# A change to a kernel

A Trainium2 kernel in raw Bass. Each change is traced through the code before it is run; then its result is given, and at the end why.

## The inputs

From the reference program:

~~~python
D_MODEL = 1024
BATCH = 1
SEQ = 256
DEPTH = 1
GRID_W = 64
CTX_LEN = 256
N_MIXERS = 2
M_HEADS = 4
M_DV = D_MODEL // M_HEADS
M_DK = M_DV // 2
M_CHUNK = 128
M_PROJ = 2 * M_HEADS * M_DK + 2 * M_HEADS * M_DV + 4 * M_HEADS
F_GROUPS = 8
F_GROUP_DIM = D_MODEL // F_GROUPS
FFN_DIM = 2816
CONV_W = 3
EPS = 1e-6
PLE_DIM = 256
MIX_WIDTH = D_MODEL
GDN_WIDTH = D_MODEL // 2
GDN_HEAD_DIM = 128
GDN_HEADS = GDN_WIDTH // GDN_HEAD_DIM
FOX_WIDTH = MIX_WIDTH - GDN_WIDTH
FOX_HEAD_DIM = 64
FOX_HEADS = FOX_WIDTH // FOX_HEAD_DIM
CONV_WIDTH = 4
CHUNK = 64
Q_BLOCK = 128
D_FF = -(-8 * D_MODEL // (3 * 256)) * 256
IN_SIZES = [3 * GDN_WIDTH, GDN_WIDTH, GDN_HEADS, GDN_HEADS, 3 * FOX_WIDTH, FOX_HEADS]
D_IN = sum(IN_SIZES)
IN_SPLITS = [sum(IN_SIZES[:i + 1]) for i in range(len(IN_SIZES) - 1)]
_drawn_inputs = setup_inputs
def setup_inputs(seed=0):
    out = dict(first_inputs(seed))
    for name, value in second_inputs(seed + 1).items():
        if name != "x":
            out[name + "_2"] = value
    return out
def setup_inputs(seed=0):
    import zlib
    import numpy as np
    out = dict(_drawn_inputs(seed))
    spreads = {}
    factors = {'ffn_conv_b': 6.832, 'ple_norm_w_2': 4.374}
    for name, (base, spread) in spreads.items():
        noise = np.random.default_rng([zlib.crc32(name.encode()), seed]).standard_normal(out[name].shape)
        drawn = base * np.exp(spread * noise) if base else spread * noise
        out[name] = __import__('jax').numpy.asarray(drawn.astype(out[name].dtype))
    for name, factor in factors.items():
        out[name] = (out[name] * factor).astype(out[name].dtype)
    return out
~~~

## The kernel

This version passes the check below. Parts that the changes do not touch are left out, as marked.

~~~python
from contextlib import ExitStack
import concourse.bass as bass
from concourse import mybir
F32 = mybir.dt.float32
F32R = mybir.dt.float32r
ALU = mybir.AluOpType
ACT = mybir.ActivationFunctionType
AX_X = mybir.AxisListType.X
P = 128
T = 256
TT = T // P
D = 1024
KD = D // P
ADA_BANKS = (0, 1, 4, 4)
MOD_COL = 256
CTX_BANKS = (2, 3, 5, 6)
CTX_ORDER = (2, 3, 0, 1)
NB = 512
EPS = 1e-6
RING = 3
GROUP = 2048
MH, DK, DV = 4, 128, 256
FF = 2816
KF = FF // P
PAIRS = KF // 2
ROUND = 3
ROUNDS = PAIRS // ROUND
GRID_W = 64
# ... lines 29 to 31 left out
FH, FD = 8, 64
# ... lines 33 to 39 stand in the diff
def plan_groups(I):
    groups, split, at = [], [], {}
    def add(w, k0, nk, c0, ncol, consumer="split"):
        if consumer == "split":
            split.append(len(groups))
        groups.append((w[k0 * P:(k0 + nk) * P, c0:c0 + ncol].rearrange("(k p) n -> p k n", p=P), nk, ncol, consumer))
    def block(name, w, c0, nk=KD, ada_after=()):
# ... lines 47 to 58 left out
        for _ in range(count):
# ... lines 60 to 79 left out
        tiles("up", I["ffn_up_w"][0], FF + 2 * j * P)
        tiles("up", I["ffn_up_w"][0], 2 * j * P)
# ... lines 82 to 84 left out
        tiles("gdn", w_in, 2 * j * P)
# ... lines 86 to 95 left out
    for j in range(PAIRS):
        tiles("gate_up", I["w_gate_up_2"][0], 2 * j * P)
# ... lines 98 to 105 stand in the diff
def two_blocks(nc, I, out):
    groups, split, at = plan_groups(I)
# ... lines 108 to 110 left out
    with ExitStack() as ctx:
        sems = {}
        def S(name):
            if name not in sems:
                sems[name] = ctx.enter_context(nc.semaphore(name))
            return sems[name]
        FAMILY = {
            "ss": (("norm1", 4), ("head", 8), ("post1", 8), ("post2", 8), ("gdn", 8), ("norm4", 4), ("norm5", 4),
# ... lines 119 to 125 stand in the diff
        for kind in ("conv_mid", "conv_done", "silu_ready", "act_hi_ready", "act_lo"):
# ... lines 127 to 130 left out
        SS = {"norm1": 0, "head": 4, "post1": 12, "norm2": 16, "post2": 20, "norm3": 24, "l2": 28, "gdn": 44,
              "norm4": 52, "norm5": 56, "final": 60}
        def base(kind, name):
            before = 0
            for stage, n in FAMILY[kind]:
                if stage == name:
                    return before
                before += n
        def sb(scope, name, shape, dt=F32):
            return scope.enter_context(nc.sbuf_tensor(name, shape, dt))
        ps = ctx.enter_context(nc.psum_tensor("ps", [P, 8, NB], F32))
        raw = sb(ctx, "raw", [P, RING, GROUP])
        w_hi = sb(ctx, "w_hi", [P, RING, GROUP], F32R)
        w_lo = sb(ctx, "w_lo", [P, RING, GROUP], F32R)
        x = sb(ctx, "x", [P, TT, D])
        full = sb(ctx, "full", [P, KD, T])
        yg = full[:].rearrange("p k t -> p (k t)").rearrange("p (t n) -> p t n", t=TT)
        h_hi = sb(ctx, "h_hi", [P, KD, T], F32R)
        h_lo = sb(ctx, "h_lo", [P, KD, T], F32R)
# ... lines 150 to 155 left out
        diag = sb(ctx, "diag", [P, 2 * TT, P])
# ... lines 157 to 160 left out
        for name, src in VEC:
# ... lines 162 to 165 left out
        cols_row = sb(ctx, "cols", [P, n_col + 2])
# ... lines 167 to 181 stand in the diff
        with ExitStack() as b1:
            gp = sb(b1, "gp", [P, 2, D])
            gp1, gp2 = gp[:, 0], gp[:, 1]
# ... lines 185 to 187 left out
            with ExitStack() as mx:
# ... lines 189 to 222 left out
                k_ctx = sb(mx, "k_ctx", [P, TT, NB])
# ... lines 224 to 229 stand in the diff
                sp1 = sb(mx, "sp1", [P, 2 * TT * 2, MH])
                b_col = sb(mx, "b_col", [P, TT * 2, MH])
                u_col = sb(mx, "u_col", [P, TT * 2, MH])
# ... lines 233 to 245 stand in the diff
            inv = r5f[:, 0:1024].rearrange("p (a i) -> p a i", i=P)
# ... lines 247 to 268 left out
            r6 = sb(b2, "r6", [P, 4, 3 * P])
# ... lines 270 to 285 left out
        with ExitStack() as b3:
            act2_hi = sb(b3, "act2_hi", [P, KF, T], F32R)
# ... lines 288 to 297 stand in the diff
        raw_in = [S(f"raw_in{i}") for i in range(RING)]
        hi_ready, lo_ready, group_used = S("hi_ready"), S("lo_ready"), S("group_used")
        ada1_used, ada2_used = S("ada1_used"), S("ada2_used")
        ada1_in = [S(f"ada1_in{i}") for i in range(len(ada_home))]
        def raw_view(g):
            _, nk, ncol, _ = groups[g]
            return raw[:, g % RING, :nk * ncol].rearrange("p (k n) -> p k n", k=nk)
        def part_view(part, s):
            _, nk, ncol, _ = groups[split[s]]
# ... lines 307 to 312 stand in the diff
            with eng.Fori(0, ROUNDS) as r:
# ... lines 314 to 319 left out
            def link(ins):
                count[0] += 1
                ins.then_inc(S(name), 1)
                eng.wait_ge(S(name), count[0])
# ... lines 324 to 326 left out
        def _(sp):
            sp.dma_start(c_rows[0:KD, :], I["c"][0].rearrange("(k p) -> k p", p=P)).then_inc(S("c_in"), 16)
            def load(g):
                if g >= RING:
                    old = g - RING
                    consumer = groups[old][3]
                    if consumer == "ada2":
                        sp.wait_ge(ada2_used, ada2.index(old) + 1)
                    else:
                        sp.wait_ge(lo_ready, split.index(old) + 1)
                sp.dma_start(raw_view(g), groups[g][0]).then_inc(raw_in[g % RING], 16)
# ... lines 338 to 393 left out
                pool.tensor_tensor(rstd[:, c0:c0 + n], s, mhalf[:, 0:n], ALU.pow).then_inc(S("rstd"), 1)
# ... lines 395 to 460 left out
            def post_norm(post, norm):
                for t in range(TT):
                    pool.wait_ge(S("ss"), base("ss", post) + 3 * (t + 1))
                    rms_scale(post, SS[post] + t, 1, halves=True)
                    pool.wait_ge(S("ss"), base("ss", post) + 3 * (t + 1) + 2)
                    rms_scale(norm, SS[norm] + t, 1, halves=True)
# ... lines 467 to 522 left out
        def _(act):
            s_next = [0]
            def hi_until(n):
                while s_next[0] < min(n, n_split):
                    s = s_next[0]
                    raw_arrived(act, split[s])
                    if s >= RING:
                        act.wait_ge(group_used, s - RING + 1)
                    act.copy(part_view(w_hi, s), raw_view(split[s])).then_inc(hi_ready, 1)
                    s_next[0] += 1
# ... lines 533 to 537 left out
            def load(dst, src, sem_name):
                act.dma_start(dst, src).then_inc(S(sem_name), 16)
            n_sums = [0]
            def sum_sq(src, c, width=D):
                n_sums[0] += 1
                act.activation(junk[:, 0:src.shape[-1]], src, ACT.Square, scale=width ** -0.5, accum_out=ss[:, c:c + 1]).then_inc(S("ss"), 1)
                act.wait_ge(S("ss"), n_sums[0])
# ... lines 545 to 560 stand in the diff
                hi_until(done + 2)
            def hi_T(name, banks, scale, shift=None, pairs=range(KD // 2)):
                for i in pairs:
                    act.wait_ge(S("tr"), base("tr", name) + i + 1)
                    for k in (2 * i, 2 * i + 1):
                        src = ps[:, banks[i], k % 2 * T:(k % 2 + 1) * T]
                        if shift is None:
                            ins = act.activation(h_hi[:, k, :], src, ACT.Copy, scale=scale(k))
                        else:
                            ins = act.activation(h_hi[:, k, :], src, ACT.Identity, scale=scale(k), bias=shift(k))
                        ins.then_inc(S("hi"), 1)
# ... lines 572 to 708 left out
            for h in range(MH):
                head_squares(h)
                if h == 1:
                    act.wait_ge(S("ada_sum"), 2)
                    act.copy(mod_sums, ps[:, 2, :]).then_inc(S("mods_out"), 1)
                    act.wait_ge(S("mods_out"), 3)
                    for j in range(4):
                        load(mod_rows[4 * j:4 * j + 4, :], mod_sums[32 * j:32 * j + 1, :].rearrange("o (k p) -> o k p", p=P), "small_in")
# ... lines 717 to 724 stand in the diff
                j = ROUND * r + u
                act.wait_ge(group_used, U0 + 2 * j + 1)
# ... lines 727 to 733 stand in the diff
                act.activation(cv[:, u], cv[:, u], ACT.Silu).then_inc(S("silu_ready"), 1)
                hi_ahead(U0 + 4, r, u)
                act.wait_ge(S("act_full"), ROUND + j + 1)
# ... lines 737 to 743 stand in the diff
            load(wsm[:, :, 8:16], I["w_in_2"][0][:, f0:f0 + FH].rearrange("(k p) n -> p k n", p=P), "small_in")
            load(gprm[:, 0:4], I["dt_bias_2"][0].partition_broadcast(P), "small_in")
# ... lines 746 to 751 stand in the diff
            act.copy(wg_parts[:, :, 0:16], wsm[:]).then_inc(S("wg_hi"), 1)
            def gdn_mid(j, ahead=True):
                s = at["gdn"][j]
# ... lines 755 to 761 stand in the diff
            def gdn_silu(j):
                for f in (2 * j, 2 * j + 1):
                    act.wait_ge(S("conv2_done"), f + 1)
                    act.activation(r5[:, f, :], r5[:, f, :], ACT.Silu).then_inc(S("conv2_silu"), 1)
# ... lines 766 to 773 left out
            def fsum_out(i):
                act.wait_ge(S("fsum_mm"), i + 1)
                act.activation(neg_c[:, 2 * i:2 * i + 2, :], ps[:, 7, :].rearrange("p (b t) -> p b t", b=2), ACT.Copy,
                               scale=-1.0).then_inc(S("neg_c_out"), 1)
# ... lines 778 to 789 left out
            def bank_out(dst, bank, want, func=None):
                if func is None:
                    act.copy(dst, ps[:, bank, :]).then_inc(S(want), 1)
                else:
                    act.activation(dst, ps[:, bank, :], func).then_inc(S(want), 1)
# ... lines 795 to 806 left out
            hi_until(at["gdn"][2] + 4)
# ... lines 808 to 813 stand in the diff
# ... lines 814 to 827 left out
            def v_out(t):
                g0 = at["fox_v"][0]
# ... lines 830 to 911 left out
            hi_until(at["att_out"][0] + 5)
# ... lines 913 to 919 stand in the diff
            hi_until(V0 + 3)
            def gate_up_step(r, u):
                j = ROUND * r + u
                act.wait_ge(group_used, V0 + 2 * j + 1)
                act.wait_ge(S("act_full"), base("act_full", "gate_up") + j + 1)
# ... lines 925 to 928 left out
                act.wait_ge(S("act_full"), base("act_full", "gate_up") + ROUND + j + 1)
# ... lines 930 to 946 stand in the diff
                for t in range(TT):
                    i = TT * n + t
                    if t == 1:
                        act.wait_ge(group_used, done + 2 * n)
                    elif n == 0:
                        act.wait_ge(S("ple_mm"), 1)
# ... lines 953 to 968 left out
        def _(dve):
# ... lines 970 to 990 left out
            def lo_until(n):
                while s_next[0] < min(n, n_split):
                    s = s_next[0]
                    while a_next[0] < len(ada2) and ada2[a_next[0]] < split[s]:
                        ada2_group()
                    dve.wait_ge(hi_ready, s + 1)
                    dve.tensor_tensor(part_view(w_lo, s), raw_view(split[s]), part_view(w_hi, s).bitcast(F32),
                                      ALU.subtract).then_inc(lo_ready, 1)
                    s_next[0] += 1
# ... lines 1000 to 1004 left out
            def lo_part(lo, src, hi, want):
                dve.tensor_tensor(lo, src, hi.bitcast(F32), ALU.subtract).then_inc(S(want), 1)
            def transposed(name, banks, scale, shift=None, pairs=range(KD // 2)):
                for k in range(2 * pairs.start, 2 * pairs.stop):
# ... lines 1009 to 1015 left out
                    ins.then_inc(S("hT"), 1)
            def diagonal(name, t, count):
# ... lines 1018 to 1030 stand in the diff
                    for n in range(2):
                        c = slice(n * NB, (n + 1) * NB)
                        r = SS[post] + t
# ... lines 1034 to 1046 stand in the diff
            def first_diagonals(c):
                dve.wait_ge(S("rstd"), c + 1)
                for t in (TT * c, TT * c + 1):
                    dve.tensor_scalar(diag[:, t, :], ident[:], rstd[:, t:t + 1], None, ALU.mult).then_inc(S("diag"), 1)
# ... lines 1051 to 1224 left out
                    dve.tensor_tensor(gain[:, c], gain[:, c], ps[:, bank + n, :], ALU.mult).then_inc(S("mods_out"), 1)
# ... lines 1226 to 1255 left out
            link(dve.tensor_tensor(mod2[:], ps[:, 7, 0:2 * KD], bias2, ALU.add))
# ... lines 1257 to 1267 stand in the diff
                j = ROUND * r + u
                for f in range(2):
# ... lines 1270 to 1276 stand in the diff
                    dve.scalar_tensor_tensor(rows[:, :, :-1], src[:, :, 1:], pcol("conv_w", 2 * KF + k), rows[:, :, :-1],
                                             ALU.mult, ALU.add).then_inc(S("conv_done"), 1)
# ... lines 1279 to 1285 stand in the diff
                lo_part(act_lo[:, pair, :], actf[:, u], act_hi[:, pair, :], "act_lo")
            rounds(dve, up_step)
            s_next[0] = U0 + 2 * PAIRS + 3
            lo_until(at["down"][1] + 2)
# ... lines 1290 to 1296 stand in the diff
                lo_until(at["gdn"][j] + 3)
# ... lines 1298 to 1304 stand in the diff
                            link(ins)
# ... lines 1306 to 1363 left out
            def bank(b):
                return heads(ps[:, b, :])
# ... lines 1366 to 1473 left out
                    dve.tensor_tensor(x[:, t, c], x[:, t, c], ps[:, OUT_BANKS[n][t], :], ALU.add).then_inc(S("x_upd"), 1)
            for t in range(TT):
                diagonal("norm4", t, base("rstd", "norm4") + t + 1)
            dve.sem_inc(S("act_full"), ROUND)
# ... lines 1478 to 1480 left out
            def gate_up_step(r, u):
                j = ROUND * r + u
# ... lines 1483 to 1506 stand in the diff
                    c = slice(n * NB, (n + 1) * NB)
                    dve.wait_ge(S("sig_ready"), i + 1)
                    link(dve.tensor_tensor(pgate[:, t, c], pgate[:, t, c], sig[:, i % 2, :], ALU.mult))
                    dve.tensor_tensor(x[:, t, c], x[:, t, c], pgate[:, t, c], ALU.add).then_inc(S("x_upd"), 1)
                    dve.wait_ge(S("x_upd"), 16 + i + 1)
                    dve.tensor_tensor(pgate[:, t, c], x[:, t, c], gp3[:, c], ALU.mult).then_inc(S("gained"), 1)
# ... lines 1513 to 1519 left out
        def _(pe):
            def mm3(dst, left, right, first, last):
                (l_hi, l_lo), (r_hi, r_lo) = left, right
                pe.matmul(dst, l_hi, r_hi, start=first, stop=False)
                pe.matmul(dst, l_hi, r_lo, start=False, stop=False)
                return pe.matmul(dst, l_lo, r_hi, start=False, stop=last)
            def weights(s):
                pe.wait_ge(lo_ready, s + 1)
                return part_view(w_hi, s), part_view(w_lo, s)
            def token_group(s, g0, nk, source, ready=None):
                a_hi, a_lo, t, bank = source
                hi, lo = part_view(w_hi, s), part_view(w_lo, s)
                tok = slice(t * P, (t + 1) * P)
                k0 = 4 * (s - g0)
                for i, k in enumerate(range(k0, min(k0 + 4, nk))):
                    if ready is not None:
                        ready(k, t)
# ... lines 1537 to 1573 stand in the diff
                    if after_first is not None and s == g0:
                        after_first()
                if tail:
                    for i, source in enumerate(sources):
                        for s in (last - 1, last):
                            weights(s)
# ... lines 1580 to 1585 stand in the diff
                s, r = in_round(s, r)
                pe.wait_ge(lo_ready, s + 1 + 2 * ROUND * r)
                hi, lo = part_view(w_hi, s), part_view(w_lo, s)
                if ready is not None:
# ... lines 1590 to 1604 left out
                    ins.then_inc(group_used, 1)
                    return
                for f in range(2):
# ... lines 1608 to 1610 left out
                    for k in range(KD):
# ... lines 1612 to 1619 stand in the diff
                        ins = pe.matmul(dst, x[:, t, k * P:(k + 1) * P], diag[:, t, :], start=True, stop=True)
                        if t == TT - 1 and k % 2:
                            ins.then_inc(S("tr"), 1)
            def hT(name):
                return lambda k, t: pe.wait_ge(S("hT"), base("hT", name) + k + 1) if t == 0 else None
            def flip(dst, src):
                n = src.shape[0]
                return pe.transpose(dst, src, ident[0:n, 0:n])
            X0, X1 = (h_hi, h_lo, 0), (h_hi, h_lo, 1)
# ... lines 1629 to 1632 left out
            def ada1_group(i):
                r, half, home = i // 2, i % 2, i % len(ada_home)
# ... lines 1635 to 1876 left out
# ... lines 1877 to 1909 stand in the diff
# ... lines 1910 to 2157 left out
            for t in range(TT):
# ... lines 2159 to 2186 stand in the diff
        'w_in_2', 'conv_w_2', 'a_log_2', 'dt_bias_2', 'gdn_norm_w_2', 'fox_f_bias_2', 'w_out_2', 'ffn_norm_w_2',
# ... lines 2188 to 2203 left out
~~~

## The check

Each version is built for the chip and then run in the instruction-level simulator with its race detector on. The run must end, and the outputs must be finite and agree with the reference within bounds. A version can fail by a data race, a semaphore race, a deadlock, NaN or inf, wrong values, a read of memory that it has not written, or a refusal by the build. The simulator fills memory that was never written with NaN and refuses most reads of bytes that still belong to an earlier tile. The race detector takes semaphore waits and drains, with what follows from them, as order. Queue order serves between TensorE's matmuls and transposes, except in the row-tile case below; on another engine it does not order a compute instruction's write after an earlier compute instruction's read, whatever the distance. It also counts as data races, when nothing orders them, two engines on one PSUM bank and 32-partition quadrant, reads included; two matmuls from different row tiles of one tiling mode into one bank and quadrant; and two Pool instructions in which different Q7 cores both read or both write the same 16 partitions, the cores being counted from each operand's start partition. A wait on an engine's compute instruction covers its earlier compute instructions. Most reads of SBUF or PSUM bytes last written under another tensor's name are refused, padding included.

## Change 1, to the kernel above

~~~diff
--- before.py
+++ after.py
@@ -33,7 +33,7 @@
 PLE = 256
 LEVELS = (2, 4, 8, 16, 32, 64)
 FOX_STEPS = ((1, None), (2, None), (3, 4), (5, 6), (7, 8), (9, None))
-NORM_BANKS = {"norm2": (6, 7, 2, 3), "norm3": (2, 3, 4, 5), "norm4": (4, 5, 6, 7), "norm5": (4, 5, 6, 7)}
+NORM_BANKS = {"norm2": (6, 7, 2, 3), "norm3": (2, 3, 4, 5), "norm4": (4, 5, 6, 7),}
 TOKEN_BANKS = (4, 5, 6, 3)
 MIX_PAIRS = (2, 3, 0, 1)
 NEG = -1.0e30
@@ -98,8 +98,6 @@
         tiles("gate_up", I["w_gate_up_2"][0], FF + 2 * j * P)
     for n in range(2):
         block("down2", I["w_down_2"][0], n * NB, KF)
-    at["ple_p"] = [len(split)]
-    add(I["w_ple_proj_2"][0], 0, 2, 0, D)
     for n in range(2):
         block("ple_g", I["w_ple_gate_2"][0], n * NB)
     return groups, split, at
@@ -119,7 +117,7 @@
                    ("final", 4)),
             "rstd": (("norm1", 2), ("head", 4), ("post1", 4), ("post2", 4), ("gdn", 2), ("norm4", 2), ("norm5", 2),
                      ("final", 2)),
-            "t0_done": (("mix_out", 1), ("down", 1), ("att_out", 1), ("ple_g", 1)),
+            "t0_done": (("mix_out", 1), ("down", 1), ("att_out", 1), ("down2", 1), ("ple_g", 1)),
             "diag": (("norm1", 4), ("norm2", 2), ("norm3", 2), ("norm4", 2), ("norm5", 2)),
         }
         FAMILY["act_full"] = (("up", ROUND + PAIRS), ("gate_up", ROUND + PAIRS))
@@ -167,15 +165,15 @@
         cols, row_of = cols_row[:, 0:n_col], cols_row[:, n_col:n_col + 2]
         def pcol(name, k):
             return cols[:, bass.ds(col[name] + k, 1)]
+        mod2 = sb(ctx, "mod2", [P, 2 * KD])
         c_rows = sb(ctx, "c_rows", [2 * KD, P])
         cpad = sb(ctx, "cpad", [P, KD, 32])
         mod = sb(ctx, "mod", [P, 2 * KD, 2])
-        mod2 = sb(ctx, "mod2", [P, 2 * KD])
-        mhalf = sb(ctx, "mhalf", [P, 16])
         ss = sb(ctx, "ss", [P, 64])
         rstd = sb(ctx, "rstd", [P, 64])
         wg_parts = sb(ctx, "wg_parts", [P, KD, 32], F32R)
         gate_rows = sb(ctx, "gate_rows", [32, 2 * T])
+        mhalf = sb(ctx, "mhalf", [P, 16])
         fold = sb(ctx, "fold", [32, 16])
         junk = sb(ctx, "junk", [P, D])
         mw = sb(ctx, "mw", [64, 2, 2, T], F32R)
@@ -224,6 +222,7 @@
                 mod_sums, mod_rows = k_ctx[:, 0, :], k_ctx[0:2 * KD, 1, 0:P]
                 bias = sb(mx, "bias", [P, 2, NB])
                 wg = sb(mx, "wg", [P, KD, 16])
+                sel = sb(mx, "sel", [64, MH, P], F32R)
                 gate = sb(mx, "gate", [P, 2 * TT, 16])
                 gate_v = gate[:].rearrange("p t (d x h) -> p (t d) x h", d=2, x=2)
                 lf = sb(mx, "lf", [P, 2 * TT * 2, MH])
@@ -233,13 +232,19 @@
                 gs_col = sb(mx, "gs_col", [P, TT * 2, MH])
                 ws_col = sb(mx, "ws_col", [P, TT * 2, MH])
                 emt = sb(mx, "emt", [P, TT * 2, MH])
-                sel = sb(mx, "sel", [64, MH, P], F32R)
                 sel_f = r4[0:64, 0:MH * P].rearrange("p (h n) -> p h n", h=MH)
             with ExitStack() as fs:
                 act_hi = sb(fs, "act_hi", [P, KF, T], F32R)
                 act_lo = sb(fs, "act_lo", [P, KF, T], F32R)
                 cv = sb(fs, "cv", [P, ROUND, 2, T])
                 actf = sb(fs, "actf", [P, ROUND, 2, T])
+                p_tok = cv[:, 0]
+                pw_raw = actf[:, 0:2].rearrange("p r f t -> p (r f t)").rearrange("p (k n) -> p k n", k=2)
+                pw_hi = sb(fs, "pw_hi", [P, 2, NB], F32R)
+                pw_lo = sb(fs, "pw_lo", [P, 2, NB], F32R)
+                p_hi = sb(fs, "p_hi", [P, 2, T], F32R)
+                p_lo = sb(fs, "p_lo", [P, 2, T], F32R)
+                p_out = sb(fs, "p_out", [P, TT, NB])
         with ExitStack() as b2:
             r5 = sb(b2, "r5", [P, 12, T])
             r5f = r5[:].rearrange("p f t -> p (f t)")
@@ -288,10 +293,6 @@
             act2_lo = sb(b3, "act2_lo", [P, KF, T], F32R)
             sil = sb(b3, "sil", [P, ROUND, 2, T])
             actf2 = sb(b3, "actf2", [P, ROUND, 2, T])
-            p_tok = sb(b3, "p_tok", [P, TT, PLE])
-            pT = sb(b3, "pT", [P, 2, T])
-            p_hi = sb(b3, "p_hi", [P, 2, T], F32R)
-            p_lo = sb(b3, "p_lo", [P, 2, T], F32R)
             gp3 = sb(b3, "gp3", [P, D])
             sig = sil[:].rearrange("p r f t -> p (r f t)")[:, 0:2 * NB].rearrange("p (a n) -> p a n", a=2)
             pgate = sb(b3, "pgate", [P, TT, D])
@@ -307,6 +308,14 @@
             return part[:, s % RING, :nk * ncol].rearrange("p (k n) -> p k n", k=nk)
         def raw_arrived(eng, g, r=0):
             eng.wait_ge(raw_in[g % RING], 16 * (g // RING + 1) + 16 * (2 * ROUND // RING) * r)
+        def up_bank(u):
+            return (2 * u + 4) % 6
+        def gdn_bank(j):
+            return j % 2 if j else 6
+        def tile_bank(t, k):
+            return ps[:, 4 + 2 * t + k // 4, k % 4 * P:(k % 4 + 1) * P]
+        def p_rows(n):
+            return out[0, :, n * NB:(n + 1) * NB].rearrange("(t p) n -> p t n", p=P)
         def in_round(s, r):
             return (s + 2 * ROUND * r, 0) if isinstance(r, int) else (s, r)
         def rounds(eng, step):
@@ -545,16 +554,33 @@
             def norm_half(name, updates, i, t, n):
                 act.wait_ge(S("x_upd"), updates + i + 1)
                 sum_sq(x[:, t, n * NB:(n + 1) * NB], SS[name] + TT * n + t)
-            def post_norm(post, norm, product, bank0, updates):
+            def p_weights_hi(n):
+                act.wait_ge(S("last_in"), 48 + 16 * n)
+                if n:
+                    act.wait_ge(S("p_mm"), n)
+                act.copy(pw_hi[:], pw_raw).then_inc(S("pw_step"), 1)
+            def p_weights_in(n):
+                load(pw_raw, I["w_ple_proj_2"][0][:, n * NB:(n + 1) * NB].rearrange("(k p) n -> p k n", p=P), "last_in")
+            def p_store(n):
+                act.wait_ge(S("p_mm"), n + 1)
+                if n:
+                    act.wait_ge(S("p_stored"), 16 * n)
+                for t in range(TT):
+                    act.copy(p_out[:, t, :], ps[:, t, :]).then_inc(S("p_out"), 1)
+                act.wait_ge(S("p_out"), TT * (n + 1))
+                act.dma_start(p_rows(n), p_out[:]).then_inc(S("p_stored"), 16)
+            def post_norm(post, norm, product, banks, updates, middle):
                 for n in range(2):
                     done = at[product][n] + at[product][1] - at[product][0]
                     hi_until(done + 2 - n)
+                    if n:
+                        middle()
                     for t in range(TT):
                         if n == 1 and t == 0:
                             act.wait_ge(S("t0_done"), base("t0_done", product) + 1)
                         else:
                             act.wait_ge(group_used, done)
-                        sum_sq(ps[:, bank0 + 2 * n + t, :], SS[post] + TT * n + t)
+                        sum_sq(ps[:, banks[n] + t, :], SS[post] + TT * n + t)
                         if n == 1:
                             for half in range(2):
                                 norm_half(norm, updates, 2 * t + half, t, half)
@@ -717,8 +743,15 @@
                 if h:
                     hi_T("y1", (0, 1, 0, 1), lambda k: pcol("m_norm", k), pairs=range(h - 1, h))
             hi_T("y1", (0, 1, 0, 1), lambda k: pcol("m_norm", k), pairs=range(MH - 1, MH))
-            post_norm("post1", "norm2", "mix_out", 2, 0)
+            load(p_tok, I["p_2"][0, 0].rearrange("(t p) n -> p t n", p=P), "last_in")
+            p_weights_in(0)
+            def p_parts():
+                act.wait_ge(S("p_step"), 1)
+                act.copy(p_hi[:], ps[:, 0, :].rearrange("p (k t) -> p k t", k=2)).then_inc(S("p_step"), 1)
+                p_weights_hi(0)
+            post_norm("post1", "norm2", "mix_out", (2, 4), 0, p_parts)
             hi_T("norm2", NORM_BANKS["norm2"], scale=lambda k: mod2[:, KD + k:KD + k + 1], shift=lambda k: mod2[:, k:k + 1])
+            p_store(0)
             U0 = at["up"][0]
             hi_until(U0 + 3)
             def up_step(r, u):
@@ -727,7 +760,7 @@
                 act.wait_ge(S("act_full"), j + 1)
                 for f in range(2):
                     k = 2 * j + f
-                    act.activation(cv[:, u, f, :], ps[:, 2 * u, f * T:(f + 1) * T], ACT.Identity,
+                    act.activation(cv[:, u, f, :], ps[:, up_bank(u), f * T:(f + 1) * T], ACT.Identity,
                                    bias=pcol("conv_b", k), scale=pcol("conv_w", KF + k)).then_inc(S("conv_mid"), 1)
                 hi_ahead(U0 + 3, r, u)
                 act.wait_ge(S("conv_done"), 2 * j + 2)
@@ -737,7 +770,9 @@
                 act.copy(act_hi[:, bass.ds(2 * j, 2), :], actf[:, u]).then_inc(S("act_hi_ready"), 1)
             rounds(act, up_step)
             s_next[0] = U0 + 2 * PAIRS + 3
-            post_norm("post2", "norm3", "down", 4, 4)
+            act.wait_ge(S("act_lo"), PAIRS)
+            p_weights_in(1)
+            post_norm("post2", "norm3", "down", (2, 6), 4, lambda: p_weights_hi(1))
             load(wsm[:, :, 0:8], I["w_in_2"][0][:, 4 * GH * GD:4 * GH * GD + 2 * GH].rearrange("(k p) n -> p k n", p=P),
                  "small_in")
             f0 = 4 * GH * GD + 2 * GH + 3 * FH * FD
@@ -746,6 +781,7 @@
             load(gprm[:, 4:8], I["a_log_2"][0].partition_broadcast(P), "small_in")
             load(gprm[:, 8:16], I["fox_f_bias_2"][0].partition_broadcast(P), "small_in")
             hi_T("norm3", NORM_BANKS["norm3"], lambda k: pcol("attn_norm", k))
+            p_store(1)
             G0 = at["gdn"][0]
             hi_until(G0 + 3)
             act.wait_ge(S("small_in"), 16 * 11)
@@ -755,7 +791,7 @@
                 hi_until(s + 3)
                 act.wait_ge(group_used, s + 1)
                 for f in range(2):
-                    act.activation(r5[:, 2 * j + f, :], ps[:, j % 2, f * T:(f + 1) * T], ACT.Copy,
+                    act.activation(r5[:, 2 * j + f, :], ps[:, gdn_bank(j), f * T:(f + 1) * T], ACT.Copy,
                                    scale=pcol("conv2", 36 + 2 * j + f)).then_inc(S("conv2_mid"), 1)
                 if ahead:
                     hi_until(s + 4)
@@ -808,6 +844,7 @@
             gdn_silu(2)
             gdn_mid(3)
             gdn_silu(3)
+            act.wait_ge(S("p_stored"), 32)
             token_squares(0)
             token_squares(1)
             fsum_out(1)
@@ -913,7 +950,8 @@
             for i in range(4):
                 norm_half("norm4", 8, i, i // 2, i % 2)
             hi_until(at["att_out"][0] + 6)
-            load(p_tok[:], I["p_2"][0, 0].rearrange("(t p) n -> p t n", p=P), "last_in")
+            for n in range(2):
+                load(pgate[:, :, n * NB:(n + 1) * NB], p_rows(n), "last_in")
             load(gp3[:], I["final_norm_w_2"].partition_broadcast(P), "last_in")
             hi_T("norm4", NORM_BANKS["norm4"], lambda k: pcol("ffn_norm", k))
             V0 = at["gate_up"][0]
@@ -930,17 +968,20 @@
                 act.copy(act2_hi[:, bass.ds(2 * j, 2), :], actf2[:, u]).then_inc(S("act_hi_ready"), 1)
             rounds(act, gate_up_step)
             s_next[0] = V0 + 2 * PAIRS + 3
-            act.wait_ge(S("p_step"), 2)
-            act.copy(p_hi[:], pT[:]).then_inc(S("p_step"), 1)
-            hi_until(at["down2"][1] + 6 + 2)
-            for i in range(4):
-                norm_half("norm5", 12, i, i % 2, i // 2)
-            hi_until(at["ple_p"][0] + 3)
-            act.wait_ge(group_used, at["ple_p"][0] + 1)
-            for n in range(2):
-                for t in range(TT):
-                    bank_out(pgate[:, t, n * NB:(n + 1) * NB], 2 * n + t, "p_out")
-            hi_T("norm5", NORM_BANKS["norm5"], lambda k: pcol("ple_norm", k))
+            def tile_hi(t):
+                for k in range(KD):
+                    act.wait_ge(S("tr"), base("tr", "norm5") + 2 * t + k // 4 + 1)
+                    act.activation(h_hi[:, k, t * P:(t + 1) * P], tile_bank(t, k), ACT.Copy, scale=pcol("ple_norm", k))\
+                        .then_inc(S("hi"), 1)
+            hi_until(at["ple_g"][0] + 1)
+            for t in range(TT):
+                norm_half("norm5", 12, t, t, 0)
+            norm_half("norm5", 12, 2, 0, 1)
+            hi_until(at["ple_g"][0] + 2)
+            tile_hi(0)
+            norm_half("norm5", 12, 3, 1, 1)
+            hi_until(at["ple_g"][0] + 3)
+            tile_hi(1)
             hi_until(n_split)
             done = at["ple_g"][0] + 2
             for n in range(2):
@@ -1018,13 +1059,17 @@
                 dve.wait_ge(S("rstd"), count)
                 c = SS[name] + t
                 dve.tensor_scalar(diag[:, t, :], ident[:], rstd[:, c:c + 1], None, ALU.mult).then_inc(S("diag"), 1)
-            def post_norm(post, norm, gain, bank0):
+            def p_weights_lo(n):
+                dve.wait_ge(S("pw_step"), 2 * n + 1)
+                lo_part(pw_lo[:], pw_raw, pw_hi[:], "pw_step")
+            def post_norm(post, norm, gain, banks, middle):
                 def gained(n, t, count):
                     dve.wait_ge(S("ss"), base("ss", post) + count)
                     c = slice(n * NB, (n + 1) * NB)
-                    link(dve.tensor_tensor(yg[:, t, c], ps[:, bank0 + 2 * n + t, :], gain[:, c], ALU.mult))
+                    link(dve.tensor_tensor(yg[:, t, c], ps[:, banks[n] + t, :], gain[:, c], ALU.mult))
                 gained(0, 0, 1)
                 gained(0, 1, 2)
+                middle()
                 for t in range(TT):
                     gained(1, t, 3 * (t + 1))
                     dve.wait_ge(S("rstd"), base("rstd", post) + 2 * t + 1)
@@ -1034,13 +1079,6 @@
                         dve.scalar_tensor_tensor(x[:, t, c], yg[:, t, c], rstd[:, r:r + 1], x[:, t, c], ALU.mult, ALU.add)\
                             .then_inc(S("x_upd"), 1)
                     diagonal(norm, t, base("rstd", post) + 2 * t + 2)
-            def residual(name, nk):
-                for n in range(2):
-                    lo_until(at[name][n] + nk + 2)
-                    dve.wait_ge(group_used, at[name][n] + nk)
-                    c = slice(n * NB, (n + 1) * NB)
-                    for t in range(TT):
-                        dve.tensor_tensor(x[:, t, c], x[:, t, c], ps[:, 4 + 2 * n + t, :], ALU.add).then_inc(S("x_upd"), 1)
             def ada1_rows(n):
                 dve.wait_ge(ada1_used, 2 * n + 2)
                 dve.tensor_copy(ada_rows[:, n, :], ps[:, ADA_BANKS[n], :]).then_inc(S("ada_rows"), 1)
@@ -1257,11 +1295,15 @@
             link(dve.scalar_tensor_tensor(mod2[:, KD:], mod2[:, KD:], 1.0, cols[:, col["pre_ffn"]:col["pre_ffn"] + KD],
                                           ALU.add, ALU.mult))
             lo_until(at["mix_out"][1] + 3)
-            post_norm("post1", "norm2", gp1, 2)
+            def p_parts():
+                dve.wait_ge(S("p_step"), 2)
+                lo_part(p_lo[:], ps[:, 0, :].rearrange("p (k t) -> p k t", k=2), p_hi[:], "p_step")
+                p_weights_lo(0)
+            post_norm("post1", "norm2", gp1, (2, 4), p_parts)
             dve.sem_inc(S("act_full"), ROUND)
             transposed("norm2", NORM_BANKS["norm2"], lambda k: mod2[:, KD + k:KD + k + 1], lambda k: mod2[:, k:k + 1])
-            def up_half(u):
-                return ps[:, 2 * u + 1, :].rearrange("p (f t) -> p f t", f=2)
+            def half_of(bank):
+                return ps[:, bank, :].rearrange("p (f t) -> p f t", f=2)
             U0 = at["up"][0]
             lo_until(U0 + 3)
             def up_step(r, u):
@@ -1270,7 +1312,7 @@
                     k = 2 * j + f
                     dve.wait_ge(S("conv_mid"), 2 * j + 2)
                     rows = cv[:, u, f, :].rearrange("p (r w) -> p r w", w=GRID_W)
-                    src = ps[:, 2 * u, f * T:(f + 1) * T].rearrange("p (r w) -> p r w", w=GRID_W)
+                    src = ps[:, up_bank(u), f * T:(f + 1) * T].rearrange("p (r w) -> p r w", w=GRID_W)
                     dve.scalar_tensor_tensor(rows[:, :, 1:], src[:, :, :-1], pcol("conv_w", k), rows[:, :, 1:],
                                              ALU.mult, ALU.add).then_inc(S("conv_left"), 1)
                     dve.wait_ge(S("conv_left"), k + 1)
@@ -1279,7 +1321,7 @@
                 lo_ahead(U0 + 3, r, u)
                 dve.wait_ge(S("silu_ready"), j + 1)
                 dve.wait_ge(group_used, U0 + 2 * j + 2)
-                dve.tensor_tensor(actf[:, u], cv[:, u], up_half(u), ALU.mult).then_inc(S("act_full"), 1)
+                dve.tensor_tensor(actf[:, u], cv[:, u], half_of(up_bank(u) + 1), ALU.mult).then_inc(S("act_full"), 1)
                 lo_ahead(U0 + 4, r, u)
                 dve.wait_ge(S("act_hi_ready"), j + 1)
                 pair = bass.ds(2 * j, 2)
@@ -1290,7 +1332,7 @@
             dve.wait_ge(S("ada_sum"), 4)
             times_gate(0, gp2)
             lo_until(at["down"][1] + 6 + 1)
-            post_norm("post2", "norm3", gp2, 4)
+            post_norm("post2", "norm3", gp2, (2, 6), lambda: p_weights_lo(1))
             transposed("norm3", NORM_BANKS["norm3"], lambda k: pcol("attn_norm", k))
             G0 = at["gdn"][0]
             def gdn(j):
@@ -1298,7 +1340,7 @@
                 dve.wait_ge(S("conv2_mid"), 2 * j + 2)
                 for f in (2 * j, 2 * j + 1):
                     for back in (1, 2, 3):
-                        src = ps[:, j % 2, (f % 2) * T:(f % 2) * T + T - back]
+                        src = ps[:, gdn_bank(j), (f % 2) * T:(f % 2) * T + T - back]
                         ins = dve.scalar_tensor_tensor(r5[:, f, back:], src, pcol("conv2", 12 * (3 - back) + f),
                                                        r5[:, f, back:], ALU.mult, ALU.add)
                         if back < 3:
@@ -1483,24 +1525,39 @@
                 lo_ahead(V0 + 3, r, u)
                 dve.wait_ge(S("silu_ready"), PAIRS + j + 1)
                 dve.wait_ge(group_used, V0 + 2 * j + 2)
-                dve.tensor_tensor(actf2[:, u], sil[:, u], up_half(u), ALU.mult).then_inc(S("act_full"), 1)
+                dve.tensor_tensor(actf2[:, u], sil[:, u], half_of(2 * u + 1), ALU.mult).then_inc(S("act_full"), 1)
                 lo_ahead(V0 + 4, r, u)
                 dve.wait_ge(S("act_hi_ready"), PAIRS + j + 1)
                 pair = bass.ds(2 * j, 2)
                 lo_part(act2_lo[:, pair, :], actf2[:, u], act2_hi[:, pair, :], "act_lo")
             rounds(dve, gate_up_step)
             s_next[0] = V0 + 2 * PAIRS + 3
-            dve.wait_ge(S("p_step"), 1)
-            dve.tensor_copy(pT[:].rearrange("p k t -> p (k t)"), ps[:, 6, :]).then_inc(S("p_step"), 1)
-            dve.wait_ge(S("p_step"), 3)
-            lo_part(p_lo[:], pT[:], p_hi[:], "p_step")
-            residual("down2", 6)
-            for t in range(TT):
-                diagonal("norm5", t, base("rstd", "norm5") + t + 1)
-            transposed("norm5", NORM_BANKS["norm5"], lambda k: pcol("ple_norm", k))
+            def residual(n, t):
+                c = slice(n * NB, (n + 1) * NB)
+                dve.tensor_tensor(x[:, t, c], x[:, t, c], ps[:, 4 + 2 * n + t, :], ALU.add).then_inc(S("x_upd"), 1)
+            def tile_lo(t):
+                for k in range(KD):
+                    tok = slice(t * P, (t + 1) * P)
+                    dve.wait_ge(S("hi"), base("hi", "norm5") + t * KD + k // 4 * 4 + 4)
+                    dve.scalar_tensor_tensor(h_lo[:, k, tok], tile_bank(t, k), pcol("ple_norm", k),
+                                             h_hi[:, k, tok].bitcast(F32), ALU.mult, ALU.subtract).then_inc(S("hT"), 1)
+            lo_until(at["down2"][1] + 2)
+            dve.wait_ge(group_used, at["down2"][0] + 6)
+            residual(0, 0)
+            residual(0, 1)
+            lo_until(at["ple_g"][0] + 1)
+            dve.wait_ge(S("t0_done"), base("t0_done", "down2") + 1)
+            residual(1, 0)
+            diagonal("norm5", 0, base("rstd", "norm5") + 1)
+            lo_until(at["ple_g"][0] + 2)
+            dve.wait_ge(group_used, at["down2"][1] + 6)
+            residual(1, 1)
+            tile_lo(0)
+            diagonal("norm5", 1, base("rstd", "norm5") + 2)
+            lo_until(at["ple_g"][0] + 3)
+            tile_lo(1)
             lo_until(n_split)
-            dve.wait_ge(S("p_out"), 4)
-            dve.wait_ge(S("last_in"), 48)
+            dve.wait_ge(S("last_in"), 16 * 7)
             for n in range(2):
                 for t in range(TT):
                     i = TT * n + t
@@ -1537,37 +1594,28 @@
                     ins = mm3(ps[:, bank, :], (a_hi[:, k, tok], a_lo[:, k, tok]), (hi[:, i, :], lo[:, i, :]),
                               k == 0, k == nk - 1)
                 return ins
-            def high_parts(s, g0, sources, name):
-                hi, lo = part_view(w_hi, s), part_view(w_lo, s)
-                for i, (a_hi, _, t, bank) in enumerate(sources):
-                    for j in range(4):
-                        k = 4 * (s - g0) + j
-                        if i == 0:
-                            pe.wait_ge(S("hi"), base("hi", name) + k + 1)
-                        tok = slice(t * P, (t + 1) * P)
-                        pe.matmul(ps[:, bank, :], a_hi[:, k, tok], hi[:, j, :], start=k == 0, stop=False)
-                        pe.matmul(ps[:, bank, :], a_hi[:, k, tok], lo[:, j, :], start=False, stop=False)
-            def low_parts(s, g0, source, name):
-                _, a_lo, t, bank = source
-                hi = part_view(w_hi, s)
+            def normed_tile(s, t, bank):
+                hi, lo = weights(s)
+                tok, g0 = slice(t * P, (t + 1) * P), at["ple_g"][0]
                 for j in range(4):
                     k = 4 * (s - g0) + j
-                    pe.wait_ge(S("hT"), base("hT", name) + k + 1)
-                    ins = pe.matmul(ps[:, bank, :], a_lo[:, k, t * P:(t + 1) * P], hi[:, j, :], start=False, stop=k == KD - 1)
+                    pe.wait_ge(S("hi"), base("hi", "norm5") + t * KD + k + 1)
+                    pe.matmul(ps[:, bank, :], h_hi[:, k, tok], hi[:, j, :], start=k == 0, stop=False)
+                    pe.matmul(ps[:, bank, :], h_hi[:, k, tok], lo[:, j, :], start=False, stop=False)
+                for j in range(4):
+                    k = 4 * (s - g0) + j
+                    pe.wait_ge(S("hT"), base("hT", "norm5") + t * KD + k + 1)
+                    ins = pe.matmul(ps[:, bank, :], h_lo[:, k, tok], hi[:, j, :], start=False, stop=k == KD - 1)
                 return ins
-            def token_block(g0, sources, nk=KD, after_first=None, ready=None, free=None, done=None, tail=None,
-                            split_of=None):
+            def token_block(g0, sources, nk=KD, after_first=None, ready=None, free=None, done=None, tail=None, middle=None):
                 last = g0 + (nk + 3) // 4 - 1
                 together = range(g0, last - 1 if tail else last + 1)
                 for s in together:
                     weights(s)
-                    if split_of is not None:
-                        high_parts(s, g0, sources, split_of)
                     for i, source in enumerate(sources):
                         if free is not None and s == g0:
                             free(i)
-                        ins = (low_parts(s, g0, source, split_of) if split_of is not None else
-                               token_group(s, g0, nk, source, ready))
+                        ins = token_group(s, g0, nk, source, ready)
                         if done is not None and s == last and i < len(sources) - 1:
                             ins.then_inc(S(done), 1)
                     ins.then_inc(group_used, 1)
@@ -1580,6 +1628,8 @@
                             ins = token_group(s, g0, nk, source, ready)
                             if i == len(sources) - 1:
                                 ins.then_inc(group_used, 1)
+                                if s < last and middle is not None:
+                                    middle()
                             elif s == last:
                                 ins.then_inc(S("t0_done"), 1)
             def feature_tiles(s, bank, r=0, ready=None, between=None):
@@ -1612,8 +1662,28 @@
                         ins = mm3(ps[:, bank, f * T:(f + 1) * T], (hi[:, k, fs_], lo[:, k, fs_]),
                                   (h_hi[:, k, :], h_lo[:, k, :]), k == 0, k == KD - 1)
                 ins.then_inc(group_used, 1)
-            def transposed(name):
-                for t in range(TT):
+            def tile_turned(t):
+                pe.wait_ge(S("diag"), base("diag", "norm5") + t + 1)
+                for k in range(KD):
+                    ins = pe.matmul(tile_bank(t, k), x[:, t, k * P:(k + 1) * P], diag[:, t, :], start=True, stop=True)
+                    if k % 4 == 3:
+                        ins.then_inc(S("tr"), 1)
+            def p_product(n):
+                pe.wait_ge(S("p_step"), 3)
+                pe.wait_ge(S("pw_step"), 2 * (n + 1))
+                if n:
+                    pe.wait_ge(S("p_out"), TT)
+                    pe.wait_ge(S("mods_out"), 5)
+                for t in range(TT):
+                    for k in range(2):
+                        tok = slice(t * P, (t + 1) * P)
+                        ins = mm3(ps[:, t, :], (p_hi[:, k, tok], p_lo[:, k, tok]), (pw_hi[:, k, :], pw_lo[:, k, :]),
+                                  k == 0, k == 1)
+                ins.then_inc(S("p_mm"), 1)
+            def transposed(name, between=None):
+                for t in range(TT):
+                    if t and between is not None:
+                        between()
                     pe.wait_ge(S("diag"), base("diag", name) + t + 1)
                     for k in range(KD):
                         dst = ps[:, NORM_BANKS[name][k // 2], k % 2 * T + t * P:k % 2 * T + (t + 1) * P]
@@ -1877,33 +1947,40 @@
             pe.wait_ge(S("h_sum"), 2 * MH)
             pe.wait_ge(S("small_in"), 16 * 6)
             flip(ps[:, 7, 0:2 * KD], mod_rows).then_inc(S("ada_sum"), 1)
+            pe.wait_ge(S("last_in"), 48)
+            for k in range(2):
+                for t in range(TT):
+                    ins = flip(ps[:, 0, k * T + t * P:k * T + (t + 1) * P], p_tok[:, t, k * P:(k + 1) * P])
+            ins.then_inc(S("p_step"), 1)
             token_block(at["mix_out"][1], [(*X0, 4), (*X1, 5)], tail="t0_done")
-            def ffn(name, norm):
+            def ffn(name, norm, bank):
                 def step(r, u):
                     pe.wait_ge(S("act_full"), base("act_full", name) + ROUND * r + u + 1)
+                    if name == "up" and u == 1:
+                        pe.wait_ge(S("p_out"), TT)
                     for half in range(2):
-                        feature_tiles(at[name][2 * u + half], 2 * u + half, r, norm if u == half == 0 else None)
+                        feature_tiles(at[name][2 * u + half], bank(u) + half, r, norm if u == half == 0 else None)
                 rounds(pe, step)
-            def second(name, first, hi, lo, before_last=None, gate=None):
+            def second(name, first, hi, lo, banks, gate=None, middle=None):
                 pe.wait_ge(S("act_full"), base("act_full", first) + PAIRS + ROUND - 2)
                 for n in range(2):
-                    token_block(at[name][n], [(hi, lo, 0, 4 + 2 * n), (hi, lo, 1, 5 + 2 * n)], nk=KF,
+                    token_block(at[name][n], [(hi, lo, 0, banks[n]), (hi, lo, 1, banks[n] + 1)], nk=KF,
                                 ready=lambda k, t: pe.wait_ge(S("act_lo"), base("act_lo", first) + k // 2 + 1) if not n and not t else None,
-                                tail="t0_done" if n and name == "down" else None, after_first=gate if n else None)
-                    if n == 0 and before_last is not None:
-                        before_last()
+                                tail="t0_done" if n else None, after_first=gate if n else None, middle=middle)
             def gate2():
                 pe.wait_ge(ada2_used, len(ada2))
                 pe.wait_ge(S("act_full"), ROUND + PAIRS)
                 gate_vector(3, 0)
-            transposed("norm2")
-            ffn("up", "norm2")
-            second("down", "up", act_hi, act_lo, gate=gate2)
-            transposed("norm3")
+            transposed("norm2", lambda: p_product(0))
+            ffn("up", "norm2", up_bank)
+            second("down", "up", act_hi, act_lo, (2, 6), gate=gate2)
+            transposed("norm3", lambda: p_product(1))
             def gdn_tiles(j, between=None):
                 if j >= 2:
                     pe.wait_ge(S("conv2_done"), 2 * (j - 1))
-                feature_tiles(at["gdn"][j], j % 2, ready="norm3" if j == 0 else None, between=between)
+                elif j == 1:
+                    pe.wait_ge(S("p_out"), 2 * TT)
+                feature_tiles(at["gdn"][j], gdn_bank(j), ready="norm3" if j == 0 else None, between=between)
             def to_tokens(i, t, bank):
                 pe.wait_ge(S("conv2_silu"), 4 * i + 4)
                 for h in range(GH):
@@ -2159,28 +2236,18 @@
                 att_out(2, t)
                 att_out(3, t)
             transposed("norm4")
-            ffn("gate_up", "norm4")
-            pe.wait_ge(S("last_in"), 48)
-            for k in range(2):
-                for t in range(TT):
-                    ins = flip(ps[:, 6, k * T + t * P:k * T + (t + 1) * P], p_tok[:, t, k * P:(k + 1) * P])
-            ins.then_inc(S("p_step"), 1)
-            second("down2", "gate_up", act2_hi, act2_lo, lambda: pe.wait_ge(S("p_step"), 2))
+            ffn("gate_up", "norm4", lambda u: 2 * u)
+            second("down2", "gate_up", act2_hi, act2_lo, (4, 6), middle=lambda: tile_turned(0))
             pe.wait_ge(S("act_full"), 2 * (ROUND + PAIRS))
-            pe.wait_ge(S("p_step"), 4)
-            s = at["ple_p"][0]
-            hi, lo = weights(s)
-            for n in range(2):
-                for t in range(TT):
-                    for k in range(2):
-                        tok, c = slice(t * P, (t + 1) * P), slice(n * NB, (n + 1) * NB)
-                        ins = mm3(ps[:, 2 * n + t, :], (p_hi[:, k, tok], p_lo[:, k, tok]), (hi[:, k, c], lo[:, k, c]),
-                                  k == 0, k == 1)
-            ins.then_inc(group_used, 1)
-            pe.wait_ge(S("x_upd"), 16)
-            transposed("norm5")
-            pe.wait_ge(S("p_out"), 4)
-            token_block(at["ple_g"][0], [(*X0, 0), (*X1, 1)], split_of="norm5", done="ple_mm")
+            for t in range(TT):
+                if t:
+                    tile_turned(t)
+                for s in (at["ple_g"][0], at["ple_g"][0] + 1):
+                    ins = normed_tile(s, t, t)
+                    if t == 1:
+                        ins.then_inc(group_used, 1)
+                if t == 0:
+                    ins.then_inc(S("ple_mm"), 1)
             token_block(at["ple_g"][1], [(*X0, 2), (*X1, 3)], tail="t0_done")
 _INS = ['x', 'c', 'ctx', 'c_ctx', 'ada_w', 'ada_b', 'pre_mix_g', 'post_mix_g', 'pre_ffn_g', 'post_ffn_g', 'ffn_up_w',
         'ffn_conv_w', 'ffn_conv_b', 'ffn_down_w', 'm_in_w', 'm_in_b', 'm_norm_g', 'm_out_w', 'p_2', 'attn_norm_w_2',
~~~

### Trace

1. Hunks in order.
- norm5 leaves `NORM_BANKS`. The `ple_p` weight group goes. `t0_done` gains down2.
- `mod2`, `mhalf` and `sel` change place. `fs` gains `pw_hi`, `pw_lo`, `p_hi`, `p_lo`, `p_out`, with `p_tok` in `cv` and `pw_raw` in `actf`. `b3` loses its p tensors.
- Helpers `up_bank`, `gdn_bank`, `tile_bank` and `p_rows` are new.
- ScalarE gets `p_weights_hi`, `p_store` and `post_norm` with a middle. It reads `out` back into `pgate`, and norm5 goes by token tile.
- VectorE gets `p_weights_lo`, `p_parts`, a per-tile `residual` and `tile_lo`.
- TensorE gets early p flips into bank 0, `p_product` inside `transposed`, new down and gdn banks, and `tile_turned` and `normed_tile`.

2. Shapes. `cv[:, 0]` is [P,2,256], which matches p_tok's (t, 256). `actf[:, 0:2]` is 1024 elements, viewed as [P,2,512], which matches half of the projection. Both are written and read under the names `cv` and `actf`, so no foreign-name read arises.

3. Space. `fs` grows by 4096+4096+2048+2048+4096 = 16384 bytes, to 73728. The visible permanent tensors come to roughly 123 KB, and `gp` adds 8192. The sum is near 205 KB, against 224 KiB less the DMA scratch. Lines 150-155, 185-187 and the `mx` sizes are left out, so the total cannot be formed. Nothing printed exceeds the limit.

4. Does `last_in` reach 48 before mix_out's second half? Printed loads before that point are p_tok and half 0 of the weights, 32 in all. The old code waited for 48 with only p_tok and gp3 printed, so one further load is in left-out lines. The new total of 7 is p_tok, two weight halves, two pgate halves, gp3 and that one. If it is issued early, 48 and then 64 (`48 + 16 * n`) are exact full counts, and no wait is met by a part of another DMA. Its place is not printed, and this stays a risk.

5. Flips into bank 0. Its earlier readers are the y1 copies in (0, 1, 0, 1), which feed mix_out's first block. ScalarE copies the bank after `p_step` 1 and raises 2. VectorE reads it after 2 and raises 3. `p_product` waits for 3, so the bank is never shared in time. Only one input of that `lo_part` is in PSUM.

6. `pw_step` runs ScalarE 1, VectorE 2, ScalarE 3, VectorE 4. Step 3 follows `p_mm` 1, which follows a TensorE wait for 2, so no two increments compete. `pw_hi` and `pw_lo` are overwritten only after `p_mm` 1.

7. Reuse of `cv` and `actf`. ScalarE writes `cv[:, 0]` in the up step after `p_step` 1, so the flips are over. VectorE writes `actf` at j = 0 after `group_used` U0+2. TensorE got there past `p_product(0)`, which waited for `pw_step` 2, so VectorE's own earlier read of `pw_raw` is ordered through TensorE. The second weight load waits for `act_lo` = 11; that value follows VectorE's last read, and ScalarE's last read through `act_hi_ready`.

8. Up banks are 4,5 / 0,1 / 2,3 for u = 0, 1, 2. Banks 4,5 held mix_out's second half, whose readers precede norm2's diagonals. Banks 0,1 wait for `p_out` 2. Banks 2,3 held norm2 tiles, read before the hT waits of u = 0 end. ScalarE, VectorE and TensorE all use the same helper. A middle trip such as j = 4 is paced by act_full 5, meaning j = 1 has been read.

9. Down. The start waits for act_full 12, so j = 8 is finished and banks 2,3 are free. The second half uses 6,7, and norm2's reads there are long past. `gate2` waits for act_full 14, so banks 0,1 (j = 10) and 4,5 (j = 9) are free for the gate and norm3. `p_product(1)` needs `mods_out` 5, that is, the two reads of banks 0,1 by `times_gate(0, gp2)`, if left-out counts are as the old wait for 3 suggests.

10. Does `post_norm` deadlock? VectorE's middle wants p_step 2 and pw_step 1, both from ScalarE's middle. That needs only mix_out's first half, the flips and the DMAs. The `lo_until(mix_out[1]+3)` before it needs ScalarE's `hi_until(done + 1)`, which precedes the middle. The order is acyclic.

11. GDN. j = 0 takes bank 6, j = 1 bank 1 after `p_out` 4, j = 2 bank 0 after conv2_done 2, j = 3 bank 1 after conv2_done 4. All readers use `gdn_bank`. Other uses of bank 6 before j = 0 is read would be in left-out lines.

12. `p_out` is rewritten after `p_stored` 16. `p_stored` 32 is awaited before `token_squares(0)`, and the readback comes much later on the same ScalarE stream. The final stores to `out` follow VectorE's wait for 112, so both DRAM hazards close. Whether a `b2` tensor covers `p_out` or `p_hi` sooner depends on left-out lines.

13. down2's tail. With L = ple_g[0], TensorE finishes tile 0 and raises `t0_done`. It then runs tile 1 on group L-2, raises group_used to L-1, and calls `tile_turned(0)`, which waits for norm5's first diagonal. VectorE has done residual(0,0), (0,1), then (1,0) after `t0_done`. ScalarE's three norm halves wait for x_upd 13, 14, 15 in that order. Pool's norm5 wait is left out. The ss order is unchanged, and tile 0 is complete at the third count. A wait for 3 serves; a wait for 4 would hang, since x_upd 16 needs the group after the middle. The old separate rstd counts per tile favour the former.

14. Banks there. `tile_bank(0, k)` is 4,5, whose residual reads precede the diagonal on VectorE. `tile_bank(1, k)` is 6,7, read by residual(1,0) and (1,1) before diagonal 1. TensorE raises `tr` after k = 3 and 7. VectorE waits for hi 4, then 8, so ScalarE and VectorE are in different banks.

15. Weight ring at norm5. hi of L needs group_used L-2, hi of L+1 needs L-1 (raised before the middle), hi of L+2 needs L. VectorE's matching `lo_until` calls come before the waits that depend on them. TensorE's tile 0 pass needs lo L+2 and tile_lo(0); diagonal 1 needs ScalarE's fourth half, after tile_hi(0). Nothing circles. Tile 1 waits for hi and hT 9 to 16, then frees L and L+1.

16. The gate outputs 0,1 wait for act_full 28. `ple_mm` 1 covers tile 0, and `group_used` L+2 covers tile 1. Starting on k = 0 in the high-part loop and stopping on the low part's k = 7 keeps one accumulation per bank. Norm5's `tr` total stays 4. `hi` and `hT` grow from 8 to 16 at the last stage, where no later base is visible.

17. Weighing. Every printed chain closes. The riskiest new access is `tile_turned(0)` inside down2's tail, closed by `pe.wait_ge(S("diag"), base("diag", "norm5") + t + 1)`. Left over are Pool's norm5 count, the extra `last_in` load and the overlays of `fs` with `mx` and `b2`. The forecast is a pass, with a hang or a race as the likeliest miss.

Verdict before the run: it passes the check (chance of passing: 75 in 100).

### Result

The version passed the check. It also gave the right result on a Trainium2 chip.

## Why change 1 passed

A near version failed with a data race:

~~~text
RaceCondition: Single-core race (core 0)
WRITE(r6) without proper synchronization with prior op READ(p_out) that updates p_stored to 32, but this WRITE only waited on p_stored >= 16. The prior op is SDMA packets on HWDGE queue of Activation (qActDynamicHW) engines 0,1,2,3,4,5,6,7,8,9,10,11,12,13,14,15 (#35 on engine 0).
Prior Instruction I-1328 : ACT DMACopy wait:S[p_out]>=4 out=[dt.float32@out_set+512:[[1024, 128], [131072, 2], [1, 512]]] in=[dt.float32@p_out_set:[[1024, 128], [512, 2], [1, 512]]] queue=qActDynamicHW mode=Copy oob_is_err=True cce_op=AluOpType.bypass single_packet=False ant_dge_precooked=True  update:S[p_stored]+=16
[cut]
~~~

From that version to this one:

~~~diff
--- before.py
+++ after.py
@@ -166,13 +166,13 @@
         def pcol(name, k):
             return cols[:, bass.ds(col[name] + k, 1)]
+        mod2 = sb(ctx, "mod2", [P, 2 * KD])
         c_rows = sb(ctx, "c_rows", [2 * KD, P])
         cpad = sb(ctx, "cpad", [P, KD, 32])
         mod = sb(ctx, "mod", [P, 2 * KD, 2])
-        mod2 = sb(ctx, "mod2", [P, 2 * KD])
-        mhalf = sb(ctx, "mhalf", [P, 16])
         ss = sb(ctx, "ss", [P, 64])
         rstd = sb(ctx, "rstd", [P, 64])
         wg_parts = sb(ctx, "wg_parts", [P, KD, 32], F32R)
         gate_rows = sb(ctx, "gate_rows", [32, 2 * T])
+        mhalf = sb(ctx, "mhalf", [P, 16])
         fold = sb(ctx, "fold", [32, 16])
         junk = sb(ctx, "junk", [P, D])
@@ -223,4 +223,5 @@
                 bias = sb(mx, "bias", [P, 2, NB])
                 wg = sb(mx, "wg", [P, KD, 16])
+                sel = sb(mx, "sel", [64, MH, P], F32R)
                 gate = sb(mx, "gate", [P, 2 * TT, 16])
                 gate_v = gate[:].rearrange("p t (d x h) -> p (t d) x h", d=2, x=2)
@@ -232,5 +233,4 @@
                 ws_col = sb(mx, "ws_col", [P, TT * 2, MH])
                 emt = sb(mx, "emt", [P, TT * 2, MH])
-                sel = sb(mx, "sel", [64, MH, P], F32R)
                 sel_f = r4[0:64, 0:MH * P].rearrange("p (h n) -> p h n", h=MH)
             with ExitStack() as fs:
@@ -845,4 +845,5 @@
             gdn_mid(3)
             gdn_silu(3)
+            act.wait_ge(S("p_stored"), 32)
             token_squares(0)
             token_squares(1)
@@ -1538,5 +1539,5 @@
                 for k in range(KD):
                     tok = slice(t * P, (t + 1) * P)
-                    dve.wait_ge(S("hi"), base("hi", "norm5") + t * KD + k + 1)
+                    dve.wait_ge(S("hi"), base("hi", "norm5") + t * KD + k // 4 * 4 + 4)
                     dve.scalar_tensor_tensor(h_lo[:, k, tok], tile_bank(t, k), pcol("ple_norm", k),
                                              h_hi[:, k, tok].bitcast(F32), ALU.mult, ALU.subtract).then_inc(S("hT"), 1)
~~~

The tightest place is the reuse of `p_out`. It belongs to `fs`, whose space `b2` takes over, and `r6` is allocated in `b2`. `p_store(1)` only starts its store: `act.dma_start(p_rows(n), p_out[:]).then_inc(S("p_stored"), 16)`. The DMA reads `p_out` in the background, and ScalarE's queue goes on.

In the near version the only printed wait on that semaphore before GDN was `act.wait_ge(S("p_stored"), 16 * n)`, which is 16 at n = 1 and covers the first store alone. Its message names WRITE(r6) against the READ(p_out) that brings `p_stored` to 32, with the writer having waited for 16 only. I-1328, at `out_set+512`, is the second half's store.

This version adds `act.wait_ge(S("p_stored"), 32)` before `token_squares(0)`. The write to `r6` is in left-out lines; likely it is in `token_squares` itself. The rule is on the skill's DMA page, and the message applies it: only the full increment shows that all of a DMA has finished. The chip result is right for this version; the near version on a chip is not run.

The trace in hindsight. The forecast was right. Step 12 decided it, but only in part: it quoted the wait for 32 and used it for the readback of `out`. It left open "Whether a `b2` tensor covers `p_out`", and the message shows that `r6` does, so that wait is its guard. Step 17 ranked `tile_turned(0)` as riskiest instead. The space total, the extra `last_in` load, Pool's norm5 count, `mods_out` 5 and the use of bank 6 rested on left-out lines (steps 3, 4, 13, 9 and 11). The pass settles them for the build and the simulator, and the right result on the chip agrees.

To carry over. When a DMA store reads a buffer in a scope whose space a later scope reuses, check that the later writer is ordered after the full semaphore count of the last store, not only of the one before it.
